# A change to a kernel

A Trainium2 kernel in raw Bass. Each change is traced through the code before it is run; then its result is given, and at the end why.

## The inputs

From the reference program:

~~~python
D_MODEL = 1024
BATCH = 1
SEQ = 1024
DEPTH = 1
DEC_BATCH = 8
DEC_SEQ = 1
PAST_LEN = 8192
PAGE_SIZE = 128
HEAD_DIM = 64
D_MIX = D_MODEL
N_Q_HEADS = 8
N_KV_HEADS = 2
Q_PER_KV = N_Q_HEADS // N_KV_HEADS
D_ATTN = N_Q_HEADS * HEAD_DIM
D_KV = N_KV_HEADS * HEAD_DIM
D_CONV = D_MIX - D_ATTN
WINDOW = 128
ATT_BLOCK = 128
CONV_WIDTH = 31
CONV_STATE = CONV_WIDTH - 1
D_IN = D_ATTN + 2 * D_KV + 2 * D_CONV
N_KEYS = 128
N_EXPERTS = N_KEYS * N_KEYS
PEER_HEADS = 8
PEER_TOPK = 16
D_KEY = 256
D_HALF = D_KEY // 2
PEER_CHUNK = 256
D_PLE = 256
EPS = 1e-6
NEG = -1e30
kernel_name = 'hymba_conformer_swa_peer_step'
_drawn_inputs = setup_inputs
def setup_inputs(seed: int = 0) -> dict:
    key = jax.random.key(seed)
    ks = jax.random.split(key, 26)
    nrm = lambda k, shape, s: s * jax.random.normal(k, shape, jnp.float32)
    L = DEPTH
    return {
        'x_prompt': nrm(ks[0], (BATCH, SEQ, D_MODEL), 1.0),
        'x_sample': nrm(ks[1], (DEC_BATCH, DEC_SEQ, D_MODEL), 1.0),
        'cache_k': nrm(ks[2], (L, DEC_BATCH, WINDOW, N_KV_HEADS, HEAD_DIM), 1.0),
        'cache_v': nrm(ks[3], (L, DEC_BATCH, WINDOW, N_KV_HEADS, HEAD_DIM), 1.0),
        'state_conv': nrm(ks[4], (L, DEC_BATCH, CONV_STATE, D_CONV), 0.5),
        'p_prompt': nrm(ks[5], (L, BATCH, SEQ, D_PLE), 1.0),
        'p_sample': nrm(ks[6], (L, DEC_BATCH, DEC_SEQ, D_PLE), 1.0),
        'norm_mix': 1.0 + nrm(ks[7], (L, D_MODEL), 0.01),
        'w_in': nrm(ks[8], (L, D_MODEL, D_IN), D_MODEL ** -0.5),
        'q_gain': 1.0 + nrm(ks[9], (L, HEAD_DIM), 0.01),
        'k_gain': 1.0 + nrm(ks[10], (L, HEAD_DIM), 0.01),
        'attn_sinks': nrm(ks[11], (L, N_Q_HEADS), 0.5),
        'conv_dw_w': nrm(ks[12], (L, CONV_WIDTH, D_CONV), CONV_WIDTH ** -0.5),
        'conv_dw_b': nrm(ks[13], (L, D_CONV), 0.01),
        'conv_ln_g': 1.0 + nrm(ks[14], (L, D_CONV), 0.01),
        'conv_ln_b': nrm(ks[15], (L, D_CONV), 0.01),
        'w_out': nrm(ks[16], (L, D_MIX, D_MODEL), D_MIX ** -0.5),
        'norm_ffn': 1.0 + nrm(ks[17], (L, D_MODEL), 0.01),
        'peer_wq': nrm(ks[18], (L, D_MODEL, PEER_HEADS * D_KEY), D_MODEL ** -0.5),
        'peer_sub_keys': nrm(ks[19], (L, 2, N_KEYS, D_HALF), D_HALF ** -0.5),
        'peer_u': nrm(ks[20], (L, N_EXPERTS, D_MODEL), D_MODEL ** -0.5),
        'peer_v': nrm(ks[21], (L, N_EXPERTS, D_MODEL), PEER_HEADS ** -0.5),
        'norm_ple': 1.0 + nrm(ks[22], (L, D_MODEL), 0.01),
        'w_ple_proj': nrm(ks[23], (L, D_PLE, D_MODEL), D_PLE ** -0.5),
        'w_ple_gate': nrm(ks[24], (L, D_MODEL, D_MODEL), D_MODEL ** -0.5),
    }
def setup_inputs(seed=0):
    import zlib
    import numpy as np
    out = dict(_drawn_inputs(seed))
    spreads = {}
    factors = {'norm_mix': 4.67,
     'q_gain': 8.0,
     'k_gain': 5.15,
     'conv_dw_b': 3.571,
     'conv_ln_g': 21.601,
     'conv_ln_b': 18.775,
     'norm_ffn': 12.784,
     'norm_ple': 200.0,
     'attn_sinks': 33.562}
    for name, (base, spread) in spreads.items():
        noise = np.random.default_rng([zlib.crc32(name.encode()), seed]).standard_normal(out[name].shape)
        drawn = base * np.exp(spread * noise) if base else spread * noise
        out[name] = __import__('jax').numpy.asarray(drawn.astype(out[name].dtype))
    for name, factor in factors.items():
        out[name] = (out[name] * factor).astype(out[name].dtype)
    return out
~~~

## The kernel

This version passes the check below. Parts that the changes do not touch are left out, as marked.

~~~python
import concourse.bass as bass
from concourse import mybir
from contextlib import ExitStack
F32 = mybir.dt.float32
U32 = mybir.dt.uint32
ALU = mybir.AluOpType
ACT = mybir.ActivationFunctionType
AX = mybir.AxisListType
P = 128
D = 1024
KD = D // P
SEQ = 1024
NT = SEQ // P
NB = 8
HEADS, KV, HD = 8, 2, 64
# ... lines 16 to 18 left out
CT = CONV // P
TAPS = 31
HIST = TAPS - 1
DIN = QW + 2 * KW + 2 * CONV
ZK, ZV, ZA, ZG = QW, QW + KW, QW + 2 * KW, QW + 2 * KW + CONV
WIN = 2 * P
SKEYS = P + 1
# ... lines 26 to 29 left out
BANK = 512
PH = 8
TOPK = 16
NKEY = 128
CHOICES = PH * TOPK
# ... lines 35 to 37 left out
PARTS = 4
LISTS = 2 * PH // PARTS
PICKS = CHOICES // PARTS
DIAGS = 4
LAG = 40
LAST = NT - 1
# ... lines 44 to 53 stand in the diff
PE_ROWS = [sum(not by_vector(t, k) for k in range(CHOICES)) for t in range(NT)]
DVE_ROWS = [CHOICES - n for n in PE_ROWS]
def v_of(t, j):
    if j >= LAG:
        return t, j - LAG
    return (t - 1, j - LAG + CHOICES) if t else None
def count_turns():
    u, v, su, sv = {}, {}, {}, {}
    n = 0
    for t in range(NT):
        for j in range(CHOICES):
# ... lines 65 to 86 stand in the diff
        self.eng, self.sem, self.base, self.n = eng, sem, base, 0
    def link(self, ins):
        self.n += 1
        ins.then_inc(self.sem, 1)
        self.eng.wait_ge(self.sem, self.base + self.n)
def carve(arena, start):
    at = [start]
    def take(*shape):
        size = 1
        for s in shape:
            size *= s
        view = arena[:, at[0]:at[0] + size]
        at[0] += size
        if len(shape) == 2:
            view = view.rearrange("p (a b) -> p a b", b=shape[1])
        elif len(shape) == 3:
            view = view.rearrange("p (a b c) -> p a b c", b=shape[1], c=shape[2])
        return view
    take.at = at
# ... lines 106 to 108 left out
def hymba_step(nc, x_prompt, x_sample, cache_k, cache_v, state_conv, p_prompt, p_sample, norm_mix, w_in,
# ... lines 110 to 113 left out
    with ExitStack() as ctx:
        def sb(name, shape, dt=F32):
            return ctx.enter_context(nc.sbuf_tensor(name, shape, dt))
# ... lines 117 to 119 left out
        arena = sb("arena", [P, ARENA])
# ... lines 121 to 123 left out
        ahead.at[0] = AHEAD
        ranking = dict(
# ... lines 126 to 130 left out
            keysT=ahead(2, NKEY),
            hT=ahead(KD, P),
            small=ahead(16))
        for name in ("wq_in", "rank_rows_in", "xq_landed", "xq_rms", "hn_ready", "hnT_ready", "hT_copied", "keysT_ready",
                     "keysT_copied", "act_rank_step", "dve_rank_step"):
            ranking[name] = ctx.enter_context(nc.semaphore(name))
# ... lines 137 to 143 left out
def mixer(nc, ident, eps, norm_cols, arena, x1, x_prompt, x_sample, cache_k, cache_v, state_conv, norm_mix, w_in,
# ... lines 145 to 149 left out
    with ExitStack() as ctx:
        def sem(name):
            return ctx.enter_context(nc.semaphore(name))
        ZB = ctx.enter_context(nc.psum_tensor("ZB", [P, 4 * BANK], F32))
        TB = ctx.enter_context(nc.psum_tensor("TB", [P, 4 * BANK], F32))
        take = carve(arena, 0)
# ... lines 156 to 160 left out
        hT = take(KD, P)
# ... lines 162 to 190 left out
        take.at[0] = s_take.at[0]
# ... lines 192 to 194 left out
        keysT = bias.rearrange("p a b -> p (a b)")[:, 0:NB * SKEYS].rearrange("p (b k) -> p b k", k=SKEYS)
# ... lines 196 to 237 left out
            def load_x(t):
                sp.wait_ge(xn_ready, t)
                sp.dma_start(x_in, x_prompt[0, bass.ds(t * P, P), :]).then_inc(x_landed, 16)
# ... lines 241 to 373 left out
            def gate_sigmoid(t, R):
                nc.scalar.activation(gate[0:R, :], ZB[0:R, ZG:ZG + CONV], ACT.Sigmoid).then_inc(sig_ready, 1)
# ... lines 376 to 475 left out
        TT = nc.vector.tensor_tensor
# ... lines 477 to 622 left out
            def transpose(out, src, rows):
                return nc.tensor.transpose(out, src, ident[0:rows, 0:rows])
# ... lines 625 to 771 left out
def experts(nc, ident, eps, norm_cols, arena, main_end, ahead_end, x1, p_prompt, p_sample, peer_u, peer_v,
            w_ple_proj, w_ple_gate, ranking, y_prompt, y_sample):
    wq_main, wq_last, wq_in = ranking["wq_main"], ranking["wq_last"], ranking["wq_in"]
    hq, gain, keysT, hT, small = (ranking[n] for n in ("hq", "gain", "keysT", "hT", "small"))
    hq_landed, hq_rms, hn_ready, hnT_ready, hT_copied = (ranking[n] for n in (
        "xq_landed", "xq_rms", "hn_ready", "hnT_ready", "hT_copied"))
    with ExitStack() as ctx:
        def sem(name):
            return ctx.enter_context(nc.semaphore(name))
        QB = ctx.enter_context(nc.psum_tensor("QB", [P, 2 * BANK], F32))
# ... lines 782 to 784 left out
        take = carve(arena, ahead_end)
        q_sb = take(LISTS, P)
        scores = take(2, LISTS * NKEY)
        cand = take(LISTS // 2, TOPK * TOPK)
        chosen = take(3, CHOICES).bitcast(U32)
        gates = take(2, CHOICES)
# ... lines 791 to 793 left out
        best = take(PH, TOPK)
# ... lines 795 to 797 left out
        best_i = take(LISTS // 2, TOPK).bitcast(U32)
        part_i = take(PICKS).bitcast(U32)
        part = take(PICKS)
        first_key = take(PICKS)
        second_key = take(PICKS)
# ... lines 803 to 812 stand in the diff
        w_ple = take(DPLE // P, D)
        w_gate = take(KD, D)
        near_rows = take(MAIN_ROWS, D)
        xf = take(D)
        h3 = take(D)
        ple = take(D)
        h3T = take(KD, P)
# ... lines 820 to 829 stand in the diff
        choice_dram = nc.dram_tensor("sample_choices", (NB, CHOICES), U32, kind="Internal").ap()
        gates_dram = nc.dram_tensor("sample_gates", (NB, CHOICES), F32, kind="Internal").ap()
        h_dram = nc.dram_tensor("sample_h", (NB, D), F32, kind="Internal").ap()
        const_made, w_fin_in = sem("b_const_made"), sem("w_finish_in")
        q_ready, q_copied, sc_ready, sc_copied = sem("q_ready"), sem("q_copied"), sem("key_scores_ready"), sem("key_scores_copied")
        lists_read, chosen_ready = sem("lists_read"), sem("chosen_ready")
        gate_shifted, gexp_ready, gates_ready = sem("gate_shifted"), sem("gate_exp_ready"), sem("gates_ready")
        landed = [sem(f"rows_landed{i}") for i in range(RING)]
# ... lines 838 to 850 stand in the diff
        def slot(turn):
            return turn % RING
        def landing(turn):
            return landed[turn % RING], 16 * (turn // RING + 1)
# ... lines 855 to 858 left out
        def gate_count(q, p):
            return p + 1 if q == 0 else PARTS + q
# ... lines 861 to 869 left out
        def x_rows(f, R):
            return hq[0:R, :] if f == SAMPLE else xf[0:R, :]
        block = ctx.enter_context(nc.Block())
        @block.sync
        def _(sp):
# ... lines 875 to 878 left out
            def load_p(f):
                if order(f):
                    sp.wait_ge(pT_ready, order(f))
                if f == SAMPLE:
                    sp.dma_start(p_rows[0:NB, :], p_sample[:, 0, :]).then_inc(p_landed, 16)
                else:
                    sp.dma_start(p_rows, p_prompt[0, f * P:(f + 1) * P, :]).then_inc(p_landed, 16)
            def load_x(f):
                sp.dma_start(xf, x1[f]).then_inc(xf_landed, 16)
            def store(f):
                sp.wait_ge(y_ready, order(f) + 1)
                if f == SAMPLE:
                    sp.dma_start(y_sample[:, 0, :], hq[0:NB, :]).then_inc(y_stored, 16)
                else:
                    sp.dma_start(y_prompt[0, f * P:(f + 1) * P, :], xf).then_inc(y_stored, 16)
# ... lines 894 to 896 left out
            load_p(0)
            sp.dma_start(w_gate, w_ple_gate.rearrange("(k p) n -> p k n", p=P)).then_inc(w_fin_in, 16)
            for t in range(1, NT):
                load_rank(t + 1)
# ... lines 901 to 928 stand in the diff
                           allow_small_or_imprecise_dtypes=True).then_inc(const_made, 1)
            steps = Chain(pool, pool_step)
# ... lines 931 to 933 left out
            def gather(table, turn, index):
                if turn >= RING:
                    pool.wait_ge(*freed[turn - RING])
                nc.gpsimd.indirect_dma_start(rows[slot(turn)], None, table, bass.IndirectOffsetOnAxis(ap=index, axis=0)
                                             ).then_inc(landed[slot(turn)], 16)
            def gather_u(t, k):
                if k % PICKS == 0:
                    pool.wait_ge(chosen_ready, t * PARTS + k // PICKS + 1)
                gather(peer_u, U_TURN[t, k], chosen[:, t % 3, k:k + 1])
            def gather_v(t, k):
                gather(peer_v, V_TURN[t, k], chosen[:, t % 3, k:k + 1])
            for t in range(NT):
                for j in range(CHOICES):
                    if t == LAST and j == U_SAMPLE:
# ... lines 948 to 960 stand in the diff
            steps = Chain(act, act_step)
            def rank_norm(q):
# ... lines 963 to 966 left out
                nc.scalar.activation(rms, ssq, ACT.Sqrt, bias=eps[:, :], scale=1.0 / D).then_inc(hq_rms, 1)
# ... lines 968 to 979 left out
            def exponentials(q, p=0, n=PARTS):
                part = slice(p * PICKS, (p + n) * PICKS)
                act.wait_ge(gate_shifted, gate_count(q, p))
                nc.scalar.activation(gates[:, q % 2, part], gates[:, q % 2, part], ACT.Exp).then_inc(gexp_ready, 1)
# ... lines 984 to 988 left out
            def gelu_of(t, p):
                part = slice(p * PICKS, (p + 1) * PICKS)
                act.wait_ge(u_used, t * CHOICES + (p + 1) * PICKS)
                nc.scalar.activation(gelu[:, part], dots[:, t % 2, part], ACT.Gelu).then_inc(gelu_ready, 1)
            def diagonal(t, k):
# ... lines 994 to 997 left out
                nc.scalar.activation(diag[:, n % DIAGS, :], ident[:, :], ACT.Copy,
                                     scale=weights[:, t % 2, k:k + 1]).then_inc(diag_ready, 1)
            def x2_square(f, R):
                x = x_rows(f, R)
                act.wait_ge(x2_ready, order(f) + 1)
                steps.link(nc.scalar.activation(h3[0:R, :], x, ACT.Square, accum_out=ssq2[0:R, :]))
                nc.scalar.activation(rms2[0:R, :], ssq2[0:R, :], ACT.Sqrt, bias=eps[0:R, :], scale=1.0 / D).then_inc(x2_rms, 1)
            def take_pT(f, R):
                act.wait_ge(pT_ready, order(f) + 1)
                nc.scalar.activation(pT[:, :, 0:R], QB[:, 0:2 * P].rearrange("p (k t) -> p k t", t=P)[:, :, 0:R],
                                     ACT.Copy).then_inc(pT_copied, 1)
            def take_ple(f, R):
                act.wait_ge(ple_ready, order(f) + 1)
# ... lines 1011 to 1018 stand in the diff
                take_scores(0, p)
            exponentials(0, 0, 1)
            for t in range(NT):
                f, q = t - 1, t + 1
                for j in range(CHOICES):
# ... lines 1024 to 1036 left out
                    for qp in parts_at(t, j, 8):
                        take_scores(*qp)
                    if t == 0:
                        for p in range(1, PARTS):
                            if j == (0, 15, 35, 57)[p]:
# ... lines 1042 to 1057 stand in the diff
                    if t == LAST and j == U_SAMPLE + 4:
                        act.wait_ge(dots8_ready, NB)
# ... lines 1060 to 1081 stand in the diff
            steps = Chain(dve, dve_step)
            def normalise(q):
                dve.wait_ge(hq_rms, q + 1)
                steps.link(nc.vector.reciprocal(rstd, rms))
                nc.vector.scalar_tensor_tensor(out=hq, in0=hq, scalar=rstd, in1=gain, op0=ALU.mult,
                                               op1=ALU.mult).then_inc(hn_ready, 1)
            def best16(values, out, out_i, n, last_read):
# ... lines 1089 to 1118 left out
            def name_experts(q, p):
                n_heads = LISTS // 2
                picks = slice(p * PICKS, (p + 1) * PICKS)
                keys = top_f.rearrange("p (h s) k -> p h s k", s=2)
# ... lines 1123 to 1133 left out
            def shift_gates(q, p=0, n=PARTS):
                heads = slice(p * PH // PARTS, (p + n) * PH // PARTS)
                out = gates[:, q % 2, :].rearrange("p (h k) -> p h k", k=TOPK)[:, heads, :]
                TT(out, best[:, heads, :], best[:, heads, 0:1].to_broadcast([P, n * PH // PARTS, TOPK]),
                   ALU.subtract).then_inc(gate_shifted, 1)
            def normalise_gates(q, p=0, n=PARTS):
                heads = slice(p * PH // PARTS, (p + n) * PH // PARTS)
                per_head = gates[:, q % 2, :].rearrange("p (h k) -> p h k", k=TOPK)[:, heads, :]
                dve.wait_ge(gexp_ready, gate_count(q, p))
                steps.link(nc.vector.tensor_reduce(sums[:, heads], per_head, AX.X, ALU.add))
                steps.link(nc.vector.reciprocal(sums[:, heads], sums[:, heads]))
                TT(per_head, per_head, sums[:, heads].unsqueeze(2).to_broadcast([P, n * PH // PARTS, TOPK]),
                   ALU.mult).then_inc(gates_ready, 1)
# ... lines 1147 to 1153 stand in the diff
                row = rows[slot(turn)]
                if k == 0:
                    dve.wait_ge(h_placed, t + 1)
                dve.wait_ge(*landing(turn))
                nc.vector.tensor_tensor_reduce(out=row, in0=row, in1=HP[:, :], scale=1.0, scalar=0.0, op0=ALU.mult,
                                               op1=ALU.add, accum_out=dots[:, t % 2, k:k + 1]).then_inc(u_used, 1)
            def add_row(t, k):
                turn, n = V_TURN[t, k], dve_count(t, k)
# ... lines 1162 to 1164 left out
                if v_turn(t, k) == 0:
                    nc.vector.tensor_scalar(XP[:, :], rows[slot(turn)], weight, None, ALU.mult).then_inc(vd_used, 1)
                else:
                    dve.wait_ge(vd_used, n)
                    nc.vector.scalar_tensor_tensor(out=XP[:, :], in0=rows[slot(turn)], scalar=weight, in1=XP[:, :],
                                                   op0=ALU.mult, op1=ALU.add).then_inc(vd_used, 1)
            def finish_x(f):
                dve.wait_ge(vd_used, sum(DVE_ROWS[:f + 1]))
                dve.wait_ge(xf_landed, (f + 1) * 16)
                steps.link(TT(xf, XP[:, :], xf, ALU.add))
# ... lines 1175 to 1184 stand in the diff
                   norm_cols[:, 1, :].unsqueeze(2).to_broadcast([P, KD, R]), ALU.mult).then_inc(h3T_copied, 1)
            def finish_sum(f, R):
                x = x_rows(f, R)
                dve.wait_ge(fin_copied, order(f) + 1)
                dve.wait_ge(ple_copied, order(f) + 1)
                steps.link(TT(ple[0:R, :], ple[0:R, :], h3[0:R, :], ALU.mult))
                TT(x, x, ple[0:R, :], ALU.add).then_inc(y_ready, 1)
# ... lines 1192 to 1195 left out
            shift_gates(0, 0, 1)
            for t in range(NT):
                f, q = t - 1, t + 1
# ... lines 1199 to 1209 stand in the diff
                            normalise_gates(0, 0, 1)
                        for p in range(1, PARTS):
                            if j == (0, 0, 20, 42)[p]:
# ... lines 1213 to 1220 left out
                    else:
# ... lines 1222 to 1225 left out
                        if j == 4:
                            weigh(t - 1, PARTS - 1)
                        if j == 40:
# ... lines 1229 to 1245 stand in the diff
                    if t == LAST and j == U_SAMPLE:
                        dve.wait_ge(hbc_landed, NB * 16)
                        for n in range(NB):
                            turn = SU_TURN[n]
                            row = rows[slot(turn)]
                            dve.wait_ge(*landing(turn))
# ... lines 1252 to 1258 stand in the diff
                    dot(t, j)
                    if v_of(t, j) and by_vector(*v_of(t, j)):
                        add_row(*v_of(t, j))
# ... lines 1262 to 1285 stand in the diff
                return nc.tensor.transpose(out, src, ident[0:rows_, 0:rows_])
            def turn_h(q):
                pe.wait_ge(hn_ready, q + 1)
                pe.wait_ge(sc_copied, q * PARTS)
# ... lines 1290 to 1313 left out
            def add_row(t, k):
                turn, n = V_TURN[t, k], pe_count(t, k)
                if v_turn(t, k) == 0 and t:
                    pe.wait_ge(x2_ready, t)
                pe.wait_ge(diag_ready, n + 1)
                pe.wait_ge(*landing(turn))
# ... lines 1320 to 1322 left out
                last.then_inc(vp_used, 1)
            def turn_p(f, R):
# ... lines 1325 to 1332 stand in the diff
                    last = transpose(QB[:, k * P:k * P + R], p_rows[0:R, k * P:(k + 1) * P], R)
                last.then_inc(pT_ready, 1)
            def ple_product(f, R):
                pe.wait_ge(pT_copied, order(f) + 1)
                for c in range(0, D, BANK):
# ... lines 1338 to 1356 stand in the diff
                        gate_product(f, R, c, first)
            pe.wait_ge(ranking["keysT_copied"], 1)
            pe.wait_ge(wq_in, KD * 16)
# ... lines 1360 to 1363 left out
            for t in range(NT):
                f, q = t - 1, t + 1
                for j in range(CHOICES):
                    if j == 12:
                        turn_h(q)
                    for qp in parts_at(t, j, 0):
                        queries(*qp, 0, after_finish=t if j > 64 else 0)
                    for qp in parts_at(t, j, 3):
                        queries(*qp, LISTS // 2)
# ... lines 1373 to 1418 stand in the diff
        'peer_sub_keys', 'peer_u', 'peer_v', 'norm_ple', 'w_ple_proj', 'w_ple_gate']
_OUTS = [(1, SEQ, D), (NB, 1, D), (1, 1, P, KV, HD), (1, 1, P, KV, HD), (1, 1, HIST, CONV), (1, NB, P, KV, HD),
# ... lines 1421 to 1437 left out
~~~

## The check

Each version is built for the chip and then run in the instruction-level simulator with its race detector on. The run must end, and the outputs must be finite and agree with the reference within bounds. A version can fail by a data race, a semaphore race, a deadlock, NaN or inf, wrong values, a read of memory that it has not written, or a refusal by the build. The simulator fills memory that was never written with NaN and refuses most reads of bytes that still belong to an earlier tile. The race detector takes semaphore waits and drains, with what follows from them, as order. Queue order serves between TensorE's matmuls and transposes, except in the row-tile case below; on another engine it does not order a compute instruction's write after an earlier compute instruction's read, whatever the distance. It also counts as data races, when nothing orders them, two engines on one PSUM bank and 32-partition quadrant, reads included; two matmuls from different row tiles of one tiling mode into one bank and quadrant; and two Pool instructions in which different Q7 cores both read or both write the same 16 partitions, the cores being counted from each operand's start partition. A wait on an engine's compute instruction covers its earlier compute instructions. Most reads of SBUF or PSUM bytes last written under another tensor's name are refused, padding included.

## Change 1, to the kernel above

~~~diff
--- before.py
+++ after.py
@@ -44,10 +44,10 @@
 SAMPLE = NT
 RANK_AT = (28, 68, 96, 124)
 RANK_FIRST_AT = (54, 78, 100, 124)
-RANK_SAMPLE_AT = (16, 34, 68, 84)
-U_SAMPLE, V_SAMPLE = 114, 92
+U_SAMPLE, V_SAMPLE = 62, 78
+SLISTS = NB * PH
 def by_vector(t, k):
-    return k % 2 == 0 if t == LAST and k >= CHOICES - LAG else k % 4 == 0
+    return k % 2 == 1 if t == LAST and k >= CHOICES - LAG else k % 4 == 0
 def v_turn(t, k):
     mine = by_vector(t, k)
     return sum(by_vector(t, i) == mine for i in range(k))
@@ -65,22 +65,21 @@
             if t == LAST and j == U_SAMPLE:
                 for b in range(NB):
                     su[b], n = n, n + 1
+            if t == LAST and j == V_SAMPLE:
+                for b in range(NB):
+                    sv[b], n = n, n + 1
             u[t, j], n = n, n + 1
             if v_of(t, j):
                 v[v_of(t, j)], n = n, n + 1
     for k in range(CHOICES - LAG, CHOICES):
-        if k == V_SAMPLE:
-            for b in range(NB):
-                sv[b], n = n, n + 1
         v[LAST, k], n = n, n + 1
     return u, v, su, sv
 U_TURN, V_TURN, SU_TURN, SV_TURN = count_turns()
-def parts_at(t, j, delay, sample_delay=None):
+def parts_at(t, j, delay):
     for p in range(PARTS):
         for q in (t, t + 1):
-            at = {1: RANK_FIRST_AT, SAMPLE: RANK_SAMPLE_AT}.get(q, RANK_AT)[p]
-            at += sample_delay if sample_delay and q == SAMPLE else delay
-            if q and (q - 1) * CHOICES + at == t * CHOICES + j:
+            at = (RANK_FIRST_AT if q == 1 else RANK_AT)[p] + delay
+            if 0 < q < NT and (q - 1) * CHOICES + at == t * CHOICES + j:
                 yield q, p
 class Chain:
     def __init__(self, eng, sem, base=0):
@@ -803,10 +802,11 @@
         sums = take(PH)
         iota16 = take(TOPK)
         eye8 = take(NB, NB)
-        w_cols = take(NB, NB)
         idxT = take(NB).bitcast(U32)
         gatesT = take(NB)
         dots8, gelu8, w8 = take(NB), take(NB), take(NB)
+        s_top_i, s_chosen = take(TOPK).bitcast(U32), take(TOPK).bitcast(U32)
+        s_gates = take(TOPK)
         far_rows = take(RING - MAIN_ROWS, D)
         assert take.at[0] <= ARENA, take.at[0]
         take = carve(arena, main_end)
@@ -820,10 +820,17 @@
         p_rows = take(DPLE)
         pT = take(2, P)
         diag = take(DIAGS, P)
+        w_cols = take(NB, NB)
+        s_lists, s_second = take(2 * TOPK), take(2 * TOPK)
         assert take.at[0] <= AHEAD, take.at[0]
         rows = [near_rows[:, i, :] for i in range(MAIN_ROWS)] + [far_rows[:, i, :] for i in range(RING - MAIN_ROWS)]
         wq = [wq_main[:, k, :] for k in range(KD - 1)] + [wq_last]
         h_bc = wq_main.rearrange("p k n -> p (k n)")[:, 0:NB * D].rearrange("p (n d) -> p n d", d=D)
+        s_q = q_sb.rearrange("p a b -> p (a b)")[:, 0:2 * SLISTS]
+        s_cand = cand.rearrange("p h c -> p (h c)")[0:SLISTS, 0:TOPK * TOPK]
+        s_match = cand.rearrange("p h c -> p (h c)")[0:SLISTS, 0:TOPK * TOPK].rearrange("p (k i) -> p k i", i=TOPK)
+        s_best, s_sums = best.rearrange("p h k -> p (h k)")[0:SLISTS, 0:TOPK], sums[0:SLISTS, 0:1]
+        s_best_i = best_i.rearrange("p h k -> p (h k)")[0:SLISTS, 0:TOPK]
         match = cand.rearrange("p h c -> p (h c)").rearrange("p (k i) -> p k i", i=TOPK)
         q_flat = q_sb.rearrange("p a b -> p (a b)")
         ssq, rms, rstd, ssq2, rms2, rstd2 = (small[:, i:i + 1] for i in range(4, 10))
@@ -838,13 +845,17 @@
         u_used, vp_used, vd_used = sem("u_rows_used"), sem("v_rows_used_pe"), sem("v_rows_used_dve")
         gelu_ready, weights_ready, diag_ready = sem("gelu_ready"), sem("weights_ready"), sem("diag_ready")
         xf_landed, xs_landed = sem("xf_landed"), sem("sample_x_landed")
-        p_landed, x2_ready, x2_rms, h3_ready = sem("p_landed"), sem("x2_ready"), sem("x2_rms"), sem("h3_ready")
+        p_landed, x2_ready, x2_rms = sem("p_landed"), sem("x2_ready"), sem("x2_rms")
         h3T_ready, h3T_copied, pT_ready, pT_copied = sem("h3T_ready"), sem("h3T_copied"), sem("pT_ready"), sem("pT_copied")
         ple_ready, ple_copied, fin_ready, fin_copied = sem("ple_ready"), sem("ple_copied"), sem("gate_product_ready"), sem("gate_copied")
         y_ready, y_stored = sem("y_ready"), sem("y_stored")
         s_stored, hbc_landed, idxT_landed, gT_landed = (sem(n) for n in ("sample_scratch_stored", "sample_h_landed", "sample_idx_landed", "sample_gates_landed"))
         cols_ready, dots8_ready, s_added = sem("weight_cols_ready"), sem("sample_dots_ready"), sem("sample_added")
         h_placed = sem("h_placed")
+        sq_ready, sq_copied, ssc_ready, ssc_copied = (sem(n) for n in ("sample_q_ready", "sample_q_copied", "sample_scores_ready", "sample_scores_copied"))
+        s_listed, s_second_landed, s_chosen_ready = sem("sample_lists_ready"), sem("sample_second_landed"), sem("sample_chosen_ready")
+        sg_shifted, sg_exp, s_gates_ready = sem("sample_gate_shifted"), sem("sample_gate_exp"), sem("sample_gates_ready")
+        rstd_ready, half_sig, half_ready = sem("x2_rstd_ready"), sem("gate_half_copied"), sem("y_half_ready")
         act_step, dve_step, pool_step = sem("b_act_step"), sem("b_dve_step"), sem("b_pool_step")
         def order(f):
             return {LAST: NT, SAMPLE: LAST}.get(f, f)
@@ -901,28 +912,38 @@
                 if t == LAST:
                     sp.wait_ge(hn_ready, SAMPLE + 1)
                     sp.dma_start(h_dram, hq[0:NB, :]).then_inc(s_stored, 16)
-                store(t - 1)
-                sp.wait_ge(y_stored, t * 16)
-                load_x(t)
-                load_p(SAMPLE if t == LAST else t)
+                else:
+                    store(t - 1)
+                    sp.wait_ge(y_stored, t * 16)
+                    load_x(t)
+                    load_p(t)
             sp.wait_ge(s_stored, 16)
             sp.wait_ge(hnT_ready, SAMPLE + 1)
             sp.dma_start(hq[0:NB, :], x1[SAMPLE, 0:NB, :]).then_inc(xs_landed, 16)
-            sp.wait_ge(q_ready, (SAMPLE + 1) * PARTS)
+            sp.wait_ge(sq_ready, PARTS)
             for n in range(NB):
                 sp.dma_start(h_bc[:, n, :], h_dram[n].partition_broadcast(P)).then_inc(hbc_landed, 16)
-            sp.wait_ge(chosen_ready, (SAMPLE + 1) * PARTS)
-            sp.dma_start(choice_dram, chosen[0:NB, SAMPLE % 3, :]).then_inc(s_stored, 16)
+            sp.wait_ge(s_listed, 1)
+            sp.dma_start(s_second[0:SLISTS, :], s_lists[SLISTS:2 * SLISTS, :]).then_inc(s_second_landed, 16)
+            sp.wait_ge(s_chosen_ready, 1)
+            sp.dma_start(choice_dram.rearrange("b (h k) -> (b h) k", k=TOPK), s_chosen[0:SLISTS, :]).then_inc(s_stored, 16)
             sp.wait_ge(s_stored, 2 * 16)
             sp.dma_start(idxT, choice_dram.rearrange("n c -> c n"), allow_slow_non_contiguous=True).then_inc(idxT_landed, 16)
-            sp.wait_ge(gates_ready, gate_count(SAMPLE, 0))
-            sp.dma_start(gates_dram, gates[0:NB, SAMPLE % 2, :]).then_inc(s_stored, 16)
+            sp.wait_ge(s_gates_ready, 1)
+            sp.dma_start(gates_dram.rearrange("b (h k) -> (b h) k", k=TOPK), s_gates[0:SLISTS, :]).then_inc(s_stored, 16)
             sp.wait_ge(s_stored, 3 * 16)
             sp.dma_start(gatesT, gates_dram.rearrange("n c -> c n"), allow_slow_non_contiguous=True).then_inc(gT_landed, 16)
+            store(LAST - 1)
+            sp.wait_ge(y_stored, LAST * 16)
+            load_x(LAST)
+            load_p(SAMPLE)
             load_p(LAST)
             store(SAMPLE)
-            store(LAST)
-            sp.wait_ge(y_stored, (NT + 1) * 16)
+            for half in range(2):
+                cols = slice(half * BANK, (half + 1) * BANK)
+                sp.wait_ge(half_ready, half + 1)
+                sp.dma_start(y_prompt[0, LAST * P:SEQ, cols], xf[:, cols]).then_inc(y_stored, 16)
+            sp.wait_ge(y_stored, (NT + 2) * 16)
         @block.gpsimd
         def _(pool):
             nc.gpsimd.iota(iota16, [[1, TOPK]], base=0, channel_multiplier=0,
@@ -948,13 +969,13 @@
                         pool.wait_ge(idxT_landed, 16)
                         for n in range(NB):
                             gather(peer_u, SU_TURN[n], idxT[:, n:n + 1])
+                    if t == LAST and j == V_SAMPLE:
+                        for n in range(NB):
+                            gather(peer_v, SV_TURN[n], idxT[:, n:n + 1])
                     gather_u(t, j)
                     if v_of(t, j):
                         gather_v(*v_of(t, j))
             for k in range(CHOICES - LAG, CHOICES):
-                if k == V_SAMPLE:
-                    for n in range(NB):
-                        gather(peer_v, SV_TURN[n], idxT[:, n:n + 1])
                 gather_v(LAST, k)
         @block.scalar
         def _(act):
@@ -1011,8 +1032,21 @@
                 act.wait_ge(y_ready, order(f))
                 nc.scalar.activation(ple[0:R, :], QB[0:R, :], ACT.Copy).then_inc(ple_copied, 1)
             def gate_sigmoid(f, R):
-                act.wait_ge(fin_ready, order(f) + 1)
-                nc.scalar.activation(h3[0:R, :], QB[0:R, :], ACT.Sigmoid).then_inc(fin_copied, 1)
+                act.wait_ge(fin_ready, 2 * order(f) + 2)
+                act.wait_ge(rstd_ready, order(f) + 1)
+                nc.scalar.activation(h3[0:R, :], QB[0:R, :], ACT.Sigmoid, scale=rstd2[0:R, :]).then_inc(fin_copied, 1)
+            def gate_half(half):
+                cols = slice(half * BANK, (half + 1) * BANK)
+                act.wait_ge(fin_ready, 2 * order(LAST) + 1 + half)
+                act.wait_ge(rstd_ready, order(LAST) + 1)
+                nc.scalar.activation(h3[:, cols], QB[:, cols], ACT.Sigmoid, scale=rstd2).then_inc(half_sig, 1)
+            def sample_queries():
+                act.wait_ge(sq_ready, PARTS)
+                nc.scalar.activation(s_q.rearrange("p (s b h) -> p s b h", s=2, b=NB),
+                                     QB[:, 0:2 * SLISTS].rearrange("p (h s b) -> p s b h", s=2, b=NB), ACT.Copy).then_inc(sq_copied, 1)
+            def sample_scores():
+                act.wait_ge(ssc_ready, 1)
+                nc.scalar.activation(scores[:, 0, 0:NKEY], QB[:, BANK:BANK + NKEY], ACT.Copy).then_inc(ssc_copied, 1)
             place_h(0)
             for p in range(PARTS):
                 take_queries(0, p)
@@ -1042,16 +1076,34 @@
                                 exponentials(0, p, 1)
                     elif j == 25:
                         exponentials(t)
-                    if q == SAMPLE and j == 107:
-                        exponentials(q)
+                    if q == SAMPLE:
+                        if j == 28:
+                            sample_queries()
+                        if j == 31:
+                            sample_scores()
+                        if j == 47:
+                            act.wait_ge(sg_shifted, 1)
+                            nc.scalar.activation(s_gates[0:SLISTS, :], s_gates[0:SLISTS, :], ACT.Exp).then_inc(sg_exp, 1)
+                        if j == 84:
+                            x2_square(SAMPLE, NB)
+                        if j == 86:
+                            take_pT(SAMPLE, NB)
+                        if j == 89:
+                            take_ple(SAMPLE, NB)
+                        if j == 105:
+                            gate_sigmoid(SAMPLE, NB)
+                        if j == 112:
+                            take_pT(LAST, P)
+                        if j == 116:
+                            take_ple(LAST, P)
                     if t:
                         if j == 43:
                             x2_square(f, P)
-                        if j == 46:
+                        if j == 39:
                             take_pT(f, P)
-                        if j == 49:
+                        if j == 42:
                             take_ple(f, P)
-                        if j == 65:
+                        if j == 58:
                             gate_sigmoid(f, P)
                     if v_of(t, j) and not by_vector(*v_of(t, j)):
                         diagonal(*v_of(t, j))
@@ -1060,22 +1112,11 @@
                         nc.scalar.activation(gelu8, dots8, ACT.Gelu).then_inc(gelu_ready, 1)
             gelu_of(LAST, PARTS - 1)
             for k in range(CHOICES - LAG, CHOICES):
-                if k == V_SAMPLE + 4:
-                    x2_square(SAMPLE, NB)
-                if k == V_SAMPLE + 6:
-                    take_pT(SAMPLE, NB)
-                if k == V_SAMPLE + 10:
-                    take_ple(SAMPLE, NB)
-                if k == V_SAMPLE + 22:
-                    gate_sigmoid(SAMPLE, NB)
-                if k == V_SAMPLE + 26:
-                    take_pT(LAST, P)
-                if k == V_SAMPLE + 30:
-                    take_ple(LAST, P)
                 if not by_vector(LAST, k):
                     diagonal(LAST, k)
             x2_square(LAST, P)
-            gate_sigmoid(LAST, P)
+            gate_half(0)
+            gate_half(1)
         TT = nc.vector.tensor_tensor
         @block.vector
         def _(dve):
@@ -1147,7 +1188,7 @@
             def weigh(t, p):
                 part = slice(p * PICKS, (p + 1) * PICKS)
                 dve.wait_ge(gates_ready, gate_count(t, p))
-                dve.wait_ge(gelu_ready, t * PARTS + p + 1 + (t == LAST and p == PARTS - 1))
+                dve.wait_ge(gelu_ready, t * PARTS + p + 1 + (t == LAST and p > 1))
                 TT(weights[:, t % 2, part], gates[:, t % 2, part], gelu[:, part], ALU.mult).then_inc(weights_ready, 1)
             def dot(t, k):
                 turn = U_TURN[t, k]
@@ -1175,10 +1216,45 @@
             def finish_x2(f):
                 dve.wait_ge(vp_used, sum(PE_ROWS[:f + 1]))
                 TT(xf, VA[:, :], xf, ALU.add).then_inc(x2_ready, 1)
-            def finish_norm(f, R):
+            def finish_rstd(f, R):
                 dve.wait_ge(x2_rms, order(f) + 1)
-                steps.link(nc.vector.reciprocal(rstd2[0:R, :], rms2[0:R, :]))
-                nc.vector.tensor_scalar(h3[0:R, :], x_rows(f, R), rstd2[0:R, :], None, ALU.mult).then_inc(h3_ready, 1)
+                if order(f):
+                    dve.wait_ge(fin_copied, order(f))
+                nc.vector.reciprocal(rstd2[0:R, :], rms2[0:R, :]).then_inc(rstd_ready, 1)
+            def finish_half(half):
+                cols = slice(half * BANK, (half + 1) * BANK)
+                dve.wait_ge(half_sig, half + 1)
+                steps.link(TT(ple[:, cols], ple[:, cols], h3[:, cols], ALU.mult))
+                TT(xf[:, cols], xf[:, cols], ple[:, cols], ALU.add).then_inc(half_ready, 1)
+            def sample_lists():
+                values, indices = s_lists[:, 0:TOPK], s_lists[:, TOPK:]
+                dve.wait_ge(ssc_copied, 1)
+                best16(scores[:, 0:1, 0:NKEY], values.unsqueeze(1), s_top_i.unsqueeze(1), 1, None)
+                nc.vector.tensor_copy(indices, s_top_i).then_inc(s_listed, 1)
+            def sample_pairs():
+                dve.wait_ge(s_second_landed, 16)
+                dve.wait_ge(s_listed, 1)
+                steps.link(TT(s_cand.rearrange("p (i j) -> p i j", j=TOPK), s_lists[0:SLISTS, 0:TOPK].unsqueeze(2).to_broadcast([SLISTS, TOPK, TOPK]),
+                              s_second[0:SLISTS, 0:TOPK].unsqueeze(1).to_broadcast([SLISTS, TOPK, TOPK]), ALU.add))
+                best16(s_cand.unsqueeze(1), s_best.unsqueeze(1), s_best_i.unsqueeze(1), 1, None)
+                nc.vector.tensor_scalar(s_gates[0:SLISTS, :], s_best, s_best[:, 0:1], None, ALU.subtract).then_inc(sg_shifted, 1)
+            def sample_names():
+                number = {0: first_key[0:SLISTS, 0:TOPK], 1: second_key[0:SLISTS, 0:TOPK]}
+                for side, (op, arg, keys) in enumerate(((ALU.logical_shift_right, 4, s_lists), (ALU.bitwise_and, 15, s_second))):
+                    s_part_i, s_part = part_i[0:SLISTS, 0:TOPK], part[0:SLISTS, 0:TOPK]
+                    steps.link(nc.vector.tensor_scalar(s_part_i, s_best_i, arg, None, op))
+                    steps.link(nc.vector.tensor_copy(s_part, s_part_i))
+                    steps.link(TT(s_match, s_part.unsqueeze(2).to_broadcast([SLISTS, TOPK, TOPK]),
+                                  iota16[0:SLISTS, :].unsqueeze(1).to_broadcast([SLISTS, TOPK, TOPK]), ALU.is_equal))
+                    steps.link(TT(s_match, s_match, keys[0:SLISTS, TOPK:].unsqueeze(1).to_broadcast([SLISTS, TOPK, TOPK]), ALU.mult))
+                    steps.link(nc.vector.tensor_reduce(number[side], s_match, AX.X, ALU.add))
+                nc.vector.scalar_tensor_tensor(out=s_chosen[0:SLISTS, :], in0=number[0], scalar=float(NKEY),
+                                               in1=number[1], op0=ALU.mult, op1=ALU.add).then_inc(s_chosen_ready, 1)
+            def sample_gates():
+                dve.wait_ge(sg_exp, 1)
+                steps.link(nc.vector.tensor_reduce(s_sums, s_gates[0:SLISTS, :], AX.X, ALU.add))
+                steps.link(nc.vector.reciprocal(s_sums, s_sums))
+                nc.vector.tensor_scalar(s_gates[0:SLISTS, :], s_gates[0:SLISTS, :], s_sums, None, ALU.mult).then_inc(s_gates_ready, 1)
             def finish_gain(f, R):
                 dve.wait_ge(h3T_ready, order(f) + 1)
                 TT(h3T[:, :, 0:R], QB[:, :].rearrange("p (k t) -> p k t", t=P)[:, :, 0:R],
@@ -1199,11 +1275,11 @@
                 for j in range(CHOICES):
                     if j == 8:
                         normalise(q)
-                    for qp in parts_at(t, j, 10, 9):
+                    for qp in parts_at(t, j, 10):
                         choose_lists(*qp)
-                    for qp in parts_at(t, j, 18, 14):
+                    for qp in parts_at(t, j, 18):
                         choose_pairs(*qp)
-                    for qp in parts_at(t, j, 26, 20):
+                    for qp in parts_at(t, j, 26):
                         name_experts(*qp)
                     if t == 0:
                         if j == 6:
@@ -1229,17 +1305,32 @@
                             finish_x(f)
                         if j == 42:
                             finish_x2(f)
-                        if j == 46:
-                            finish_norm(f, P)
-                        if j == 54:
+                        if j == 45:
+                            finish_rstd(f, P)
+                        if j == 47:
                             finish_gain(f, P)
-                        if j == 67:
+                        if j == 60:
                             finish_sum(f, P)
                     if q == SAMPLE:
-                        if j == 105:
-                            shift_gates(q)
-                        if j == 110:
-                            normalise_gates(q)
+                        if j == 33:
+                            sample_lists()
+                        if j == 38:
+                            sample_pairs()
+                        if j == 43:
+                            sample_names()
+                        if j == 49:
+                            sample_gates()
+                        if j == V_SAMPLE + 4:
+                            x = x_rows(SAMPLE, NB)
+                            dve.wait_ge(s_added, NB)
+                            dve.wait_ge(xs_landed, 16)
+                            TT(x, QB[0:NB, :], x, ALU.add).then_inc(x2_ready, 1)
+                        if j == 87:
+                            finish_rstd(SAMPLE, NB)
+                        if j == 94:
+                            finish_gain(SAMPLE, NB)
+                        if j == 107:
+                            finish_sum(SAMPLE, NB)
                     for p in range(PARTS - 1):
                         if j == (p + 1) * PICKS + 4:
                             weigh(t, p)
@@ -1252,7 +1343,7 @@
                             nc.vector.tensor_tensor_reduce(out=row, in0=row, in1=h_bc[:, n, :], scale=1.0, scalar=0.0, op0=ALU.mult,
                                                            op1=ALU.add, accum_out=dots8[:, n:n + 1]).then_inc(dots8_ready, 1)
                     if t == LAST and j == U_SAMPLE + 9:
-                        dve.wait_ge(gelu_ready, NT * PARTS)
+                        dve.wait_ge(gelu_ready, LAST * PARTS + 2)
                         dve.wait_ge(gT_landed, 16)
                         steps.link(TT(w8, gatesT, gelu8, ALU.mult))
                         TT(w_cols, eye8, w8.unsqueeze(2).to_broadcast([P, NB, NB]), ALU.mult).then_inc(cols_ready, 1)
@@ -1262,24 +1353,14 @@
             for k in range(CHOICES - LAG, CHOICES):
                 if k == CHOICES - PICKS - 5:
                     weigh(LAST, PARTS - 1)
-                if k == V_SAMPLE + 2:
-                    x = x_rows(SAMPLE, NB)
-                    dve.wait_ge(s_added, NB)
-                    dve.wait_ge(xs_landed, 16)
-                    TT(x, QB[0:NB, :], x, ALU.add).then_inc(x2_ready, 1)
-                if k == V_SAMPLE + 8:
-                    finish_norm(SAMPLE, NB)
-                if k == V_SAMPLE + 16:
-                    finish_gain(SAMPLE, NB)
-                if k == V_SAMPLE + 24:
-                    finish_sum(SAMPLE, NB)
                 if by_vector(LAST, k):
                     add_row(LAST, k)
             finish_x(LAST)
             finish_x2(LAST)
-            finish_norm(LAST, P)
             finish_gain(LAST, P)
-            finish_sum(LAST, P)
+            finish_rstd(LAST, P)
+            finish_half(0)
+            finish_half(1)
         @block.tensor
         def _(pe):
             def transpose(out, src, rows_):
@@ -1325,8 +1406,10 @@
                 pe.wait_ge(p_landed, (order(f) + 1) * 16)
                 if order(f) >= LAST:
                     pe.wait_ge(fin_copied, order(f))
+                elif f == LAST - 1:
+                    pe.wait_ge(ssc_copied, 1)
                 else:
-                    pe.wait_ge(sc_copied, (f + 2) * PARTS + (2 if f == LAST - 1 else 1))
+                    pe.wait_ge(sc_copied, (f + 2) * PARTS + 1)
                 if f == SAMPLE:
                     pe.wait_ge(x2_ready, order(f) + 1)
                 for k in range(2):
@@ -1338,19 +1421,32 @@
                     for k in range(2):
                         last = nc.tensor.matmul(QB[0:R, c:c + BANK], pT[:, k, 0:R], w_ple[:, k, c:c + BANK], start=(k == 0), stop=(k == 1))
                 last.then_inc(ple_ready, 1)
-            def turn_h3(f, R):
-                pe.wait_ge(h3_ready, order(f) + 1)
+            def turn_x2(f, R):
+                pe.wait_ge(x2_ready, order(f) + 1)
                 pe.wait_ge(ple_copied, order(f) + 1)
                 pe.wait_ge(h3T_copied, order(f))
                 for k in range(KD):
-                    last = transpose(QB[:, k * P:k * P + R], h3[0:R, k * P:(k + 1) * P], R)
+                    last = transpose(QB[:, k * P:k * P + R], x_rows(f, R)[:, k * P:(k + 1) * P], R)
                 last.then_inc(h3T_ready, 1)
             def gate_product(f, R, c, first):
                 pe.wait_ge(h3T_copied, order(f) + 1)
                 for k in range(first, first + KD // 2):
                     last = nc.tensor.matmul(QB[0:R, c:c + BANK], h3T[:, k, 0:R], w_gate[:, k, c:c + BANK], start=(k == 0), stop=(k == KD - 1))
-                if c and first:
+                if first:
                     last.then_inc(fin_ready, 1)
+            def sample_queries(p):
+                pe.wait_ge(hT_copied, SAMPLE + 1)
+                for m in range(p * LISTS, (p + 1) * LISTS):
+                    for k in range(KD):
+                        last = nc.tensor.matmul(QB[:, m * NB:(m + 1) * NB], wq[k][:, m * P:(m + 1) * P], hT[:, k, 0:NB],
+                                                start=(k == 0), stop=(k == KD - 1))
+                last.then_inc(sq_ready, 1)
+            def sample_scores():
+                pe.wait_ge(sq_copied, 1)
+                for side in range(2):
+                    last = nc.tensor.matmul(QB[side * SLISTS:(side + 1) * SLISTS, BANK:BANK + NKEY], s_q[:, side * SLISTS:(side + 1) * SLISTS],
+                                            keysT[:, side, :], start=True, stop=True)
+                last.then_inc(ssc_ready, 1)
             def gate_products(f, R):
                 for c in range(0, D, BANK):
                     for first in range(0, KD, KD // 2):
@@ -1373,46 +1469,52 @@
                     for qp in parts_at(t, j, 6):
                         key_scores(*qp)
                     if t:
-                        if t == 1 and j == 44:
+                        if t == 1 and j == 37:
                             pe.wait_ge(w_fin_in, 2 * 16)
+                        if j == 37:
+                            turn_p(f, P)
+                        if j == 40:
+                            ple_product(f, P)
                         if j == 44:
-                            turn_p(f, P)
-                        if j == 47:
-                            ple_product(f, P)
-                        if j == 50:
-                            turn_h3(f, P)
+                            turn_x2(f, P)
                         for quarter in range(4):
-                            if j == 56 + 2 * quarter:
+                            if j == 49 + 2 * quarter:
                                 gate_product(f, P, quarter // 2 * BANK, quarter % 2 * (KD // 2))
+                    if t == LAST:
+                        for p in range(PARTS):
+                            if j == 16 + 3 * p:
+                                sample_queries(p)
+                        if j == 30:
+                            sample_scores()
+                        if j == V_SAMPLE:
+                            pe.wait_ge(cols_ready, 1)
+                            pe.wait_ge(fin_copied, LAST)
+                            for n in range(NB):
+                                turn = SV_TURN[n]
+                                pe.wait_ge(*landing(turn))
+                                for c in range(0, D, BANK):
+                                    last = nc.tensor.matmul(QB[0:NB, c:c + BANK], w_cols[:, n, :], rows[slot(turn)][:, c:c + BANK],
+                                                            start=(n == 0), stop=(n == NB - 1))
+                                last.then_inc(s_added, 1)
+                        if j == 84:
+                            turn_p(SAMPLE, NB)
+                        if j == 87:
+                            ple_product(SAMPLE, NB)
+                        if j == 92:
+                            turn_x2(SAMPLE, NB)
+                        for quarter in range(4):
+                            if j == 96 + 2 * quarter:
+                                gate_product(SAMPLE, NB, quarter // 2 * BANK, quarter % 2 * (KD // 2))
+                        if j == 110:
+                            turn_p(LAST, P)
+                        if j == 114:
+                            ple_product(LAST, P)
                     if v_of(t, j) and not by_vector(*v_of(t, j)):
                         add_row(*v_of(t, j))
             for k in range(CHOICES - LAG, CHOICES):
-                if k == V_SAMPLE:
-                    pe.wait_ge(cols_ready, 1)
-                    pe.wait_ge(fin_copied, LAST)
-                    pe.wait_ge(sc_copied, (SAMPLE + 1) * PARTS)
-                    for n in range(NB):
-                        turn = SV_TURN[n]
-                        pe.wait_ge(*landing(turn))
-                        for c in range(0, D, BANK):
-                            last = nc.tensor.matmul(QB[0:NB, c:c + BANK], w_cols[:, n, :], rows[slot(turn)][:, c:c + BANK],
-                                                    start=(n == 0), stop=(n == NB - 1))
-                        last.then_inc(s_added, 1)
-                if k == V_SAMPLE + 5:
-                    turn_p(SAMPLE, NB)
-                if k == V_SAMPLE + 8:
-                    ple_product(SAMPLE, NB)
-                if k == V_SAMPLE + 12:
-                    turn_h3(SAMPLE, NB)
-                if k == V_SAMPLE + 18:
-                    gate_products(SAMPLE, NB)
-                if k == V_SAMPLE + 25:
-                    turn_p(LAST, P)
-                if k == V_SAMPLE + 28:
-                    ple_product(LAST, P)
                 if not by_vector(LAST, k):
                     add_row(LAST, k)
-            turn_h3(LAST, P)
+            turn_x2(LAST, P)
             gate_products(LAST, P)
 _INS = ['x_prompt', 'x_sample', 'cache_k', 'cache_v', 'state_conv', 'p_prompt', 'p_sample', 'norm_mix', 'w_in', 'q_gain',
         'k_gain', 'attn_sinks', 'conv_dw_w', 'conv_dw_b', 'conv_ln_g', 'conv_ln_b', 'w_out', 'norm_ffn', 'peer_wq',
~~~

### Trace

1. The diff, hunk by hunk.
- Constants: `RANK_SAMPLE_AT` goes, `U_SAMPLE, V_SAMPLE = 62, 78`, `SLISTS` = 64, and the odd/even choice of vector rows in the tail flips.
- `count_turns`: the sample V turns move into the t = 7 loop at j = 78. `parts_at` now yields only q < 8.
- Space: `s_top_i`, `s_chosen`, `s_gates` are added and `w_cols` moves; `s_lists` and `s_second` are new; views are taken over `q_sb`, `cand`, `best`, `sums`.
- Semaphores: `sq_*`, `ssc_*`, `s_listed`, `s_chosen_ready`, `sg_*`, `rstd_ready`, `half_sig`, `half_ready`; `h3_ready` goes.
- SP: sample DMAs come before `store(6)`, and the last store is halved. Pool: sample V gathers at j = 78.
- ACT: sample copies and the exponential, sigmoid with `scale=rstd2`, halves for the last tile.
- DVE: `weigh` threshold, sample lists/pairs/names/gates, `finish_rstd`, `finish_half`, and the `cols_ready` block waiting on `LAST * PARTS + 2`.
- PE: `turn_x2`, two `fin_ready` increments per tile, sample queries and scores in QB, sample V rows at j = 78.

2. Is the ranking drain consistent? For q = 7, p = 3, key scores fall at 124 + 6 = 130, so t = 7, j = 2. `sc_copied` ends at 8 * 4 = 32. `turn_h(8)` waits `q * PARTS` = 32, and no wait on 36 remains in the printed lines. Closed.

3. Are the sample queries right? `m` runs over 16 lists at `m * NB`, filling QB columns 0 to 127, with groups opened one after another. ACT waits `sq_ready` 4, then reorders (h s b) to (s b h), so row b*8+h matches `"b (h k) -> (b h) k"`. Scores go to bank 1, columns 512 to 639, partitions 0 and 64, each with K = 128. PE waits `sq_copied` before them. `q_sb` was last read by PE at j = 2, covered by `sq_ready`. Closed.

4. Can ACT overwrite `scores[:, 0, 0:NKEY]` while DVE still reads it? The last ranking read is `choose_lists(7, 3)` at j = 6, before `normalise(8)` at j = 8 on DVE. PE's `turn_h` waits `hn_ready` 9, then comes `sq_ready`, on which ACT waits. The chain covers those reads.

5. Lists: `s_lists[SLISTS:2 * SLISTS, :]` is moved by DMA to rows 0 to 63 of `s_second`, after `s_listed`. `sample_pairs` waits `s_second_landed` 16 and `s_listed` 1. The names use linked steps. The copy of `s_top_i` right after `best16` depends on the ending of `best16`, whose lines are left out; no finding rests on it. Exponential and gates pair through `sg_shifted`, `sg_exp`, `s_gates_ready`, each 1.

6. Does SP block DVE? SP needs `s_chosen_ready` (j = 43) and `s_gates_ready` (j = 49) before `store(6)` at `y_ready` 7 (j = 60). Pool blocks at j = 62 on `idxT_landed`, while DVE needs only earlier gathers to reach j = 43. `load_x(7)` follows `y_stored` 112. No cycle.

7. The new normalisation: sigmoid(rstd * (x*g)W) equals the old formula, because the scale is per row. `fin_ready` gains two per tile: tile 0 waits 2, SAMPLE (order 7) waits 16, LAST waits 17 and 18. `finish_rstd` waits `fin_copied` order(f), protecting the previous read of `rstd2`; LAST waits 8, which the SAMPLE sigmoid supplies. `gate_half(0)` reads bank 0 while PE writes bank 1, so no bank is shared. `take_ple(LAST)` waits `y_ready` 8, which covers the last readers of `h3` and `ple`. Closed.

8. QB order at t = 7: `turn_p(6)` waits `ssc_copied`; sample V rows wait `fin_copied` 7; the DVE add waits `s_added` 8; `turn_p(SAMPLE)` waits `x2_ready` 8; `turn_p(LAST)` waits `fin_copied` 8. Each handover holds.

9. Count `gelu_ready`, which only ACT raises. `gelu_of(t, p)` adds one for each of four parts. `weigh(t, p)` without its correction waits `t * PARTS + p + 1`, so entering t = 7's own parts the count is 28: part 0 gives 29. The sample increment is `nc.scalar.activation(gelu8, dots8, ACT.Gelu).then_inc(gelu_ready, 1)` at ACT j = 66. The old code had the sample at j = 118 after parts 0, 1, 2 (29, 30, 31), so 32, matching `NT * PARTS`.
The new code has `weigh` add one when `p > 1`, so part 2 waits 32 and part 1 waits 30. That places part 1 at 30 and the sample at 31.

10. Which increment does the reader of `gelu8` wait for? At DVE j = 71 it is `dve.wait_ge(gelu_ready, LAST * PARTS + 2)` = 30, then `TT(w8, gatesT, gelu8, ALU.mult)`. With part 1 at 30, that wait is met before the sample activation has completed. The printed lines leave out where ACT calls `gelu_of(7, 1)`. If it stood after the sample activation instead, the sample would be 30 and part 1 would be 31. Then `weigh(7, 1)` at DVE j = 68, waiting 30, would read `gelu[:, part]` unordered. Both placements leave one read short by one.

11. Does another wait close it? `gT_landed` follows from `s_gates_ready` at j = 49, too early. `dots8_ready` runs from DVE to ACT, the wrong way. The remaining route is a row landing: the pool waited `freed[turn - RING]`, possibly PE's `vp_used`, hence ACT's `diag_ready`. ACT issues diagonal (7, 26) at j = 66 before the sample activation, so it must be diagonal (7, 27) or later. Before the j = 71 block DVE's last landing is U(7, 70). Counting back: V29, U69, V28, U68, V27. V27 is five turns earlier, so only a ring of at most five rows would carry the order. `RING` is left out; it is split into near and far rows of 4 KiB, and a ring that short is unlikely. For `weigh(7, 1)` in the other placement, the same route would have to cover an even shorter distance.

12. Would the value be visibly stale? ACT is paced by the same rows, so the sample activation probably finishes well before j = 71. NaN or a read of unwritten bytes is less likely than a detector report of unordered accesses to `gelu8`.

13. Space: the far side changes by -64 + 48 floats. The other side grows by 192 - 0 floats (`w_cols` 64, lists 64, 768 bytes); its total cannot be formed.

14. Weighing: QB handovers, turn order and the halved ending hold. The fault found is the threshold 30, where the sample activation needs 31. It leaves ACT's write of `gelu8` unordered with DVE's read (or the `gelu` part in the other placement), unless the ring is very short. A data race is the forecast.

Verdict before the run: it fails with a data race (chance of passing: 12 in 100).

### Result

The version failed with a data race.

~~~text
RaceCondition: Single-core race (core 0)
READ(arena) without proper synchronization with prior op WRITE(arena) which is Activation instruction #1142, but this READ is only synchronized with Activation instructions through #1139.
Prior Instruction I-13084 : ACT Activation wait:S[sample_dots_ready]>=8 out=[dt.float32@arena_set+51704:[[52900, 128], [1, 8]]] in=[dt.float32@arena_set+51696:[[52900, 128], [1, 8]], 0, 1, 0] func=ActivationFunctionType.Gelu  update:S[gelu_ready]++1
Current Instruction I-18674 : DVE TensorTensor wait:S[sample_gates_landed]>=16 out=[dt.float32@arena_set+51712:[[52900, 128], [1, 8]]] in=[dt.float32@arena_set+51688:[[52900, 128], [1, 8]], dt.float32@arena_set+51704:[[52900, 128], [1, 8]]] op=AluOpType.mult  update:S[b_dve_step]++1
~~~

## Trying a fix

Step 10 found it. Activation #1142 is the sample's Gelu writing `gelu8`; the DVE TensorTensor reading `gelu8` is ordered only through #1139. The race shows 30 precedes the sample increment. The reader needs 31, hence `LAST * PARTS + 3`; the `weigh` thresholds already fit.

~~~diff
--- before.py
+++ after.py
@@ -1344,5 +1344,5 @@
                                                            op1=ALU.add, accum_out=dots8[:, n:n + 1]).then_inc(dots8_ready, 1)
                     if t == LAST and j == U_SAMPLE + 9:
-                        dve.wait_ge(gelu_ready, LAST * PARTS + 2)
+                        dve.wait_ge(gelu_ready, LAST * PARTS + 3)
                         dve.wait_ge(gT_landed, 16)
                         steps.link(TT(w8, gatesT, gelu8, ALU.mult))
~~~

Count 31 includes the sample activation, so the product waits for `gelu8`. ACT reaches that activation from dots that DVE makes at j = 62, and part 1 needs only `dot(7, 63)`, both before j = 71, so no cycle appears. Parts 2 and 3 still wait 32 and 33. The race may have hidden a fault in the later sample finish or the halved ending, but their printed handovers hold; the left-out `freed` table remains a small risk. Chance of passing: 85 in 100.

The patched version passed the check.

The run confirms that the wait for 31 orders `gelu8` before its reader, and that no second fault was hidden behind it for this check; the patched version was not run on a chip. The patch cures the fault. It gives up only the early start of that multiply, which was the race, and keeps the sample's move to `U_SAMPLE` = 62. The forecast's 32 and 33 for parts 2 and 3 agree with `weigh`.

## Why change 1 failed

The rule that decides: a wait for at least a count orders a reader after a producer only if the count cannot be reached before the producer has completed, whether by its own increment or by that of a later instruction on its engine, or if another chain of waits gives the order. It comes from the code's counts and the checker's report. Before the change the same block waited `NT * PARTS` = 32, the sample's own increment at its old place behind three parts.

The Trainium skill's overview says the engines run in parallel and synchronise only through semaphores, and calls unsynchronised access to the same memory a real hazard. A chip could therefore multiply by whatever `gelu8` held before and put wrong weights into `w_cols`.

The trace in hindsight. The forecast was right, by the real cause. Steps 9 and 10 decided it, and they hold.

Step 13 is false in a number, and the verdict does not rest on it: `w_cols` takes 64 floats and `s_lists` and `s_second` take 32 each, so that side grows by 128 floats, 512 bytes, not by 192 floats, 768 bytes.

Step 10 kept two places open for the left-out ACT call of `gelu_of(7, 1)`. The message settles the first, since the unordered read is of `gelu8`, and the patched version passes. Step 11 rested on the left-out `RING` and a guess that it exceeds five; the report shows that no row landing closed the gap. The doubt in step 5 about the ending of `best16` is settled for the checker by the patched version.

To carry over. When a block that raises a shared counting semaphore moves to another place in the sequence, recount every threshold on that semaphore from the new order, including the wait of the block's own consumer.
